# A change to a kernel

A Trainium2 kernel in Tile. Each change is traced through the code before it is run; then its result is given, and at the end why.

## The inputs

From the reference program:

~~~python
D_MODEL = 1024
BATCH = 1
SEQ = 256
DEPTH = 1
CONV_DIM = 512
CONV_GROUPS = 8
CONV_K = 3
HGRN_HEADS = 4
HGRN_DK = 128
HGRN_DV = 128
HGRN_FDIM = HGRN_HEADS * HGRN_DK
HGRN_VDIM = HGRN_HEADS * HGRN_DV
CHUNK = 32
N_BRANCH = 2
IN_COL_SIZES = (CONV_DIM, CONV_DIM, CONV_DIM,
                HGRN_FDIM, HGRN_FDIM, HGRN_FDIM, HGRN_VDIM, HGRN_VDIM,
                D_MODEL, D_MODEL)
IN_COLS = 3 * CONV_DIM + 3 * HGRN_FDIM + 2 * HGRN_VDIM + N_BRANCH * D_MODEL
N_EXPERTS = 32
TOP_K = 4
D_FF = D_MODEL
SWIGLU_ALPHA = 1.702
SWIGLU_LIMIT = 7.0
MOE_BLOCK = 256
DN_ALPHA = (2.0 * DEPTH) ** 0.25
DN_BETA = (8.0 * DEPTH) ** -0.25
LN_EPS = 1e-5
RMS_EPS = 1e-6
kernel_name = "hybrid_conv_hgrn2_moe_deepnorm_encoder"
_drawn_inputs = setup_inputs
def setup_inputs(seed: int = 0) -> dict:
    key = jax.random.key(seed)
    ks = jax.random.split(key, 20)
    f32 = jnp.float32
    def nrm(k, shape, s):
        return jax.random.normal(k, shape, f32) * s
    return {
        "x": nrm(ks[0], (BATCH, SEQ, D_MODEL), 1.0),
        "w_in": nrm(ks[1], (DEPTH, D_MODEL, IN_COLS), D_MODEL ** -0.5),
        "conv_w": nrm(ks[2], (DEPTH, CONV_K, CONV_DIM), CONV_K ** -0.5),
        "p_a": nrm(ks[3], (DEPTH, CONV_DIM, D_MODEL), CONV_DIM ** -0.5),
        "hgrn_lb_logits": nrm(ks[4], (2, DEPTH + 1, HGRN_FDIM), 0.3),
        "hgrn_norm_w": 1.0 + nrm(ks[5], (DEPTH, HGRN_VDIM), 0.02),
        "p_b": nrm(ks[6], (DEPTH, HGRN_VDIM, D_MODEL), HGRN_VDIM ** -0.5),
        "w_o": nrm(ks[7], (DEPTH, D_MODEL, D_MODEL), D_MODEL ** -0.5 * DN_BETA),
        "ln1_g": 1.0 + nrm(ks[8], (DEPTH, D_MODEL), 0.02),
        "ln1_b": nrm(ks[9], (DEPTH, D_MODEL), 0.02),
        "w_router": nrm(ks[10], (DEPTH, D_MODEL, N_EXPERTS), D_MODEL ** -0.5),
        "b_router": nrm(ks[11], (DEPTH, N_EXPERTS), 0.01),
        "w1": nrm(ks[12], (DEPTH, N_EXPERTS, D_MODEL, 2 * D_FF), D_MODEL ** -0.5),
        "b1": nrm(ks[13], (DEPTH, N_EXPERTS, 2 * D_FF), 0.01),
        "w2": nrm(ks[14], (DEPTH, N_EXPERTS, D_FF, D_MODEL), D_FF ** -0.5 * DN_BETA),
        "b2": nrm(ks[15], (DEPTH, N_EXPERTS, D_MODEL), 0.01),
        "ln2_g": 1.0 + nrm(ks[16], (DEPTH, D_MODEL), 0.02),
        "ln2_b": nrm(ks[17], (DEPTH, D_MODEL), 0.02),
    }
def setup_inputs(seed=0):
    import zlib
    import numpy as np
    out = dict(_drawn_inputs(seed))
    spreads = {}
    factors = {'hgrn_lb_logits': 5.659,
     'hgrn_norm_w': 8.0,
     'b_router': 3.28,
     'b1': 8.0,
     'b2': 8.0,
     'ln2_g': 2.857,
     'ln2_b': 2.874}
    for name, (base, spread) in spreads.items():
        noise = np.random.default_rng([zlib.crc32(name.encode()), seed]).standard_normal(out[name].shape)
        drawn = base * np.exp(spread * noise) if base else spread * noise
        out[name] = __import__('jax').numpy.asarray(drawn.astype(out[name].dtype))
    for name, factor in factors.items():
        out[name] = (out[name] * factor).astype(out[name].dtype)
    return out
~~~

## The kernel

This version passes the check below. Parts that the changes do not touch are left out, as marked.

~~~python
from contextlib import ExitStack
import concourse.bass as bass
import concourse.tile as tile
from concourse import mybir
from concourse._compat import with_exitstack
from concourse.bass import ds
from concourse.masks import make_identity
F32 = mybir.dt.float32
BF16 = mybir.dt.bfloat16
I32 = mybir.dt.int32
U32 = mybir.dt.uint32
F32R = mybir.dt.float32r
AF = mybir.ActivationFunctionType
OP = mybir.AluOpType
AX = mybir.AxisListType
P = 128
T = 256
NT = T // P
DM = 1024
NK = DM // P
CONV = 512
NH = 4
CH = 32
NCH = T // CH
NE = 32
TOPK = 4
DFF = 1024
CAP = 64
OFF = 1024.0
AHEAD = 400
NA, NB, NC_, ND = 4, 8, 4, 3
DN_ALPHA = 2.0 ** 0.25
LIMIT = 7.0
SW_ALPHA = 1.702
LN_EPS = 1e-5
RMS_EPS = 1e-6
@with_exitstack
def encoder(ctx: ExitStack, tc: tile.TileContext, x, w_in, conv_w, p_a, lbl, norm_w, p_b, w_o, ln1_g, ln1_b,
# ... lines 39 to 44 left out
    mm = nc.tensor.matmul
    H2 = 2 * P
    const = ctx.enter_context(tc.tile_pool(name="const", bufs=1))
    psum = ctx.enter_context(tc.tile_pool(name="psum", bufs=4, space=bass.MemoryType.PSUM))
    chunks_a = ctx.enter_context(tc.tile_pool(name="chunks_a", bufs=NA, side="right"))
    mix_ctx = ExitStack()
    m1 = mix_ctx.enter_context(tc.tile_pool(name="operands", bufs=1))
    sp = mix_ctx.enter_context(tc.tile_pool(name="split", bufs=3))
    m2_ctx = ExitStack()
    mp = m2_ctx.enter_context(tc.tile_pool(name="mixer", bufs=1))
    hg_ctx = ExitStack()
    hp = hg_ctx.enter_context(tc.tile_pool(name="hgrn", bufs=1, side="right"))
    def bank(tag, name):
        return psum.tile([P, 512], F32, name=name, tag=tag)
    def rows_chunk(src, k, pool=chunks_a, cuts=1):
        ck = pool.tile([P, 2048], F32, name="ck")
        if k == 1:
            nc.sync.dma_start(ck, src)
            return ck
        v, src = ck.rearrange("p (k f) -> p k f", k=k), src.rearrange("(k p) f -> p k f", p=P)
        for i in range(cuts):
            ks = slice(i * k // cuts, (i + 1) * k // cuts)
            nc.sync.dma_start(v[:, ks], src[:, ks])
        return v
    xs = const.tile([P, NT, DM], F32, name="xs")
    nc.sync.dma_start(xs[:, 0, :], x[0:P, :])
    nc.sync.dma_start(xs[:, 1, :], x[P:T, :])
    xh = m1.tile([P, NK, T], F32R, name="xh", tag="xh")
    xl = m1.tile([P, NK, T], F32R, name="xl", tag="xl")
    yah = m1.tile([P, 4, T], F32R, name="yah", tag="yah")
    yal = m1.tile([P, 4, T], F32R, name="yal", tag="yal")
    ybh = m1.tile([P, 4, T], F32R, name="ybh", tag="ybh")
    ybl = m1.tile([P, 4, T], F32R, name="ybl", tag="ybl")
    NR = 64
    rows = mp.tile([NR, P], F32, name="rows")
# ... lines 80 to 86 left out
    ident = const.tile([P, P], F32, name="ident")
    make_identity(nc, ident)
    mhalf = const.tile([P, 2], F32, name="mhalf")
    nc.vector.memset(mhalf, -0.5)
    for kk in range(NK // 2):
        tp = bank("b" if kk % 2 else "a", "tp")
        tv = tp.rearrange("p (k t) -> p k t", k=2)
        for k2 in range(2):
            for tt in range(NT):
                k = 2 * kk + k2
                nc.tensor.transpose(tv[:, k2, tt * P:(tt + 1) * P], xs[:, tt, k * P:(k + 1) * P], ident)
        ks = slice(2 * kk, 2 * kk + 2)
        nc.scalar.copy(xh[:, ks, :], tv)
        nc.vector.tensor_tensor(xl[:, ks, :], tv, xh[:, ks, :], op=OP.subtract)
    seg = mp.tile([P, 2 * T], F32, name="seg")
    nc.vector.memset(seg, 1.0)
    nc.vector.memset(seg.rearrange("p (c t) -> p c t", t=CH)[:, :, 0:1], 0.0)
    smask_f = mp.tile([P, 2, NT, CH], F32, name="smask_f")
# ... lines 105 to 111 left out
    smask = mp.tile([P, 2, NT, CH], U32, name="smask")
    nc.vector.tensor_copy(smask, smask_f)
    tri = const.tile([P, P], BF16, name="tri")
# ... lines 115 to 119 left out
    ones_sq = const.tile([P, P], BF16, name="ones_sq")
    nc.vector.memset(ones_sq, 1.0)
    iota_e = const.tile([P, NE], F32, name="iota_e")
    nc.gpsimd.iota(iota_e, pattern=[[1, NE]], base=0, channel_multiplier=0, allow_small_or_imprecise_dtypes=True)
    iota_s = const.tile([P, CAP], F32, name="iota_s")
    nc.gpsimd.iota(iota_s, pattern=[[1, CAP]], base=-int(OFF), channel_multiplier=0,
                   allow_small_or_imprecise_dtypes=True)
    ones_row = const.tile([1, P], F32, name="ones_row")
    nc.vector.memset(ones_row, 1.0)
    stack = const.tile([P, NE], F32, name="stack")
# ... lines 130 to 132 left out
    sel = const.tile([96, NE], BF16, name="sel")
# ... lines 134 to 136 left out
    cols = const.tile([P, NR], F32, name="cols")
# ... lines 138 to 142 left out
    lmax = mp.tile([P, 2, NH], F32, name="lmax")
    nc.vector.tensor_max(lmax, lg4[:, :, 0], lg4[:, :, 1])
    lex = mp.tile([P, 2, 2, NH], F32, name="lex")
# ... lines 146 to 148 left out
    lsum = mp.tile([P, 2, NH], F32, name="lsum")
    nc.vector.tensor_add(lsum, lex[:, :, 0], lex[:, :, 1])
    nc.vector.reciprocal(lsum, lsum)
    lb = mp.tile([P, 2, NH], F32, name="lb")
    nc.vector.tensor_mul(lb, lex[:, :, 0], lsum)
    oml = mp.tile([P, 2, NH], F32, name="oml")
    nc.vector.tensor_scalar(oml, lb, -1.0, 1.0, op0=OP.mult, op1=OP.add)
    def mm3(dst, st, mv, start, stop):
        for i, (a, b) in enumerate(((0, 0), (0, 1), (1, 0))):
            mm(dst, st[a], mv[b], start=start and i == 0, stop=stop and i == 2, skip_group_check=True)
    def two_parts(hi, lo, src, eng):
        nc.scalar.copy(hi, src)
        eng.tensor_tensor(lo, src, hi, op=OP.subtract)
    qT = mp.tile([P, NH, T], F32, name="qT", tag="qT")
    gwT = mp.tile([P, NH, T], F32, name="gwT")
    sg = mp.tile([P, 4, 2, 2, T], F32, name="sg")
    vm = hp.tile([P, NT, 2, 4, P], F32, name="vm")
    nc.gpsimd.memset(vm, 0.0)
    dgs = []
    for i in range(2):
        dg = hp.tile([P, NT, P], F32, name=f"dg{i}")
        nc.gpsimd.memset(dg, 0.0)
        dgs.append(dg)
    mxh = mxl = None
    op_, held = [], []
    steps = []
    later = []
    def add_step(src, shape, products, after=None, tiles=None):
        steps.append((src, shape, products, after, tiles))
    parts = {}
    def split(n):
        src, shape, _, _, tiles = steps[n]
        src = src()
        if tiles:
            hi, lo = tiles()
        else:
            hi = sp.tile([P] + shape, F32R, name="hi")
            lo = sp.tile([P] + shape, F32R, name="lo")
        nc.scalar.copy(hi, src)
        (nc.gpsimd if n % 4 == 3 else nc.vector).tensor_tensor(lo, src, hi, op=OP.subtract)
        parts[n] = (hi, lo)
    tasks = []
    def run(first, last):
        for n in range(first, last):
            if n + 2 < len(steps):
                split(n + 2)
            todo, later[:] = later[:], []
            for f in todo:
                f()
            _, _, products, after, _ = steps[n]
            products(parts.pop(n))
            if after:
                later.append(after)
            for t in list(tasks):
                if n >= t[0] and next(t[1], "end") == "end":
                    tasks.remove(t)
    def project(c0, after, natural=False):
        state = {}
        def half(h):
            def src():
                if h == 0:
                    state["ck"] = rows_chunk(w_in[:, c0:c0 + H2], NK, cuts=2 if c0 == 1536 else 1)
                return state["ck"][:, h * 4:h * 4 + 4, :]
            def products(w):
                if h == 0:
                    state["ps"] = bank("a", "pj").rearrange("p (i f) -> p i f", i=2)
                pv = state["ps"]
                for i in range(2):
                    s = slice(i * P, (i + 1) * P)
                    for k4 in range(4):
                        k = h * 4 + k4
                        st, sp_ = h == 0 and i == 0 and k4 == 0, k == NK - 1
                        if natural:
                            mm3(pv[:, i, :], (xh[:, k, s], xl[:, k, s]), (w[0][:, k4, :], w[1][:, k4, :]), st, sp_)
                        else:
                            mm3(pv[:, i, :], (w[0][:, k4, s], w[1][:, k4, s]), (xh[:, k, :], xl[:, k, :]), st, sp_)
            return src, products
        for h in range(2):
            src, products = half(h)
            add_step(src, [4, H2], products, (lambda: after(state["ps"])) if h else None)
    sig, vs, fac = {}, {}, {}
    def got_q(p):
        def f(ps):
            hs = slice(2 * p, 2 * p + 2)
            nc.scalar.activation(qT[:, hs, :], ps, AF.Sigmoid)
            later.append(lambda: nc.vector.tensor_mul(qT[:, hs, :], qT[:, hs, :], ps))
        return f
    def got_f(p, d):
        def f(ps):
            if d == 0:
                sig[p] = hp.tile([P, 2, 2, T], F32, name="s", tag="s", bufs=3)
            nc.scalar.activation(sig[p][:, d], ps, AF.Sigmoid)
        return f
    def got_i(p):
        def f(ps):
            vs[p] = hp.tile([P, NT, 2, P], F32, name="v", bufs=2)
            nc.vector.tensor_copy(vs[p], ps.rearrange("p n (h e) -> p n h e", h=2))
        return f
    def factors(p):
        s = sig[p]
        for d in range(2):
            for h2 in range(2):
                h = 2 * p + h2
                nc.vector.tensor_scalar(s[:, d, h2], s[:, d, h2], oml[:, d, h:h + 1], lb[:, d, h:h + 1], op0=OP.mult,
                                        op1=OP.add)
        yield
        lf = hp.tile([P, 2, 2, T], F32, name="lf")
        nc.scalar.activation(lf, s, AF.Ln)
        kk = hp.tile([P, 2, 2, T], F32, name="kk")
        nc.gpsimd.tensor_scalar(kk, s, -1.0, 1.0, op0=OP.mult, op1=OP.add)
        yield
        b = hp.tile([P, 2, 2 * T], F32, name="b")
        lff = lf.rearrange("p d h t -> p d (h t)")
        nc.vector.tensor_tensor_scan(b[:, 0, :], seg, lff[:, 0, :], 0.0, op0=OP.mult, op1=OP.add)
        nc.vector.tensor_tensor_scan(b[:, 1, ::-1], seg, lff[:, 1, ::-1], 0.0, op0=OP.mult, op1=OP.add)
        yield
        p0, nchk = b.ap[0], 2 * NCH
        b4 = b.rearrange("p d (c t) -> p d c t", t=CH)
        bref = bass.AP(tensor=b.tensor, offset=b.offset + CH // 2 - 1, ap=[p0, [2 * T + 1, 2], [CH, nchk], [0, CH]])
        blast = bass.AP(tensor=b.tensor, offset=b.offset + CH - 1, ap=[p0, [2 * T - CH + 1, 2], [CH, nchk], [0, CH]])
        qt = hp.tile([P, 2, 2, T], F32, name="qt")
        kt = hp.tile([P, 2, 2, T], F32, name="kt")
        kd = hp.tile([P, 2, 2, T], F32, name="kd")
        flat = lambda z: z.rearrange("p d h t -> p (d h t)")
        four = lambda z: z.rearrange("p d h (c t) -> p d (h c) t", t=CH)
        xx = hp.tile([P, 2, 2, T], F32, name="xx", tag="s", bufs=3)
        nc.vector.tensor_tensor(four(xx), b4, bref, op=OP.subtract)
        nc.gpsimd.tensor_tensor(four(kd), blast, b4, op=OP.subtract)
        yield
        qb = qT[:, None, 2 * p:2 * p + 2, :].to_broadcast([P, 2, 2, T])
        nc.scalar.activation(flat(qt), flat(xx), AF.Exp)
        yield
        nc.scalar.activation(flat(kt), flat(xx), AF.Exp, scale=-1.0)
        nc.vector.tensor_mul(qt, qt, qb)
        yield
        nc.scalar.activation(flat(kd), flat(kd), AF.Exp)
        nc.vector.tensor_mul(kt, kt, kk)
        yield
        eb, qp = lf, xx
        nc.scalar.activation(flat(eb), b.rearrange("p d t -> p (d t)"), AF.Exp)
        nc.gpsimd.tensor_tensor(kd, kd, kk, op=OP.mult)
        yield
        nc.gpsimd.tensor_tensor(qp, eb, qb, op=OP.mult)
        for c4 in range(4):
            r = slice(c4 * CH, (c4 + 1) * CH)
            nc.vector.tensor_copy(vm[r, :, :, c4, :], vs[p][r])
        fac[p] = (qt, kt, kd, qp, eb)
        yield
    def head(h):
# ... lines 298 to 301 left out
        for d in range(2):
            for tt in range(NT):
                for c4 in range(4):
                    sl = slice(tt * P + c4 * CH, tt * P + (c4 + 1) * CH)
                    mm(sc[c4 * CH:(c4 + 1) * CH, d, tt, :], kt[:, d, h2, sl], qt[:, d, h2, sl], start=True, stop=True)
        ktp = bank("b", "ktp")
# ... lines 308 to 311 left out
        cf = hp.tile([P, 2, NT, CH], F32, name="cf", bufs=2)
        nc.gpsimd.memset(cf, 0.0)
        yield
        kn = hp.tile([P, 2, NT, P], F32, name="kn", bufs=2)
        nc.scalar.copy(kn, kv4)
        nc.vector.copy_predicated(cf, smask, sc)
        for c4 in range(4):
            r = slice(c4 * CH, (c4 + 1) * CH)
            nc.vector.tensor_add(dg[r, :, r], cf[r, 0], cf[r, 1])
        yield
        S = hp.tile([P, 2, NCH, P], F32, name="S")
        for i in range(2):
            kvp = []
            for d in range(2):
                tt = i if d == 0 else 1 - i
                kvp.append(bank("b", "kvp").rearrange("p (c e) -> p c e", c=4))
                mm(kvp[d], kn[:, d, tt, :], vm[:, tt, h2, :, :], start=True, stop=True)
            yield
            for n in range(4 * i, min(4 * i + 4, NCH - 1)):
                for d in range(2):
                    step = 1 if d == 0 else -1
                    c = (0 if d == 0 else NCH - 1) + step * n
                    if n == 0:
                        nc.vector.tensor_copy(S[:, d, c + step, :], kvp[d][:, c % 4, :])
                    else:
                        last = c * CH + (CH - 1 if d == 0 else 0)
                        nc.vector.scalar_tensor_tensor(S[:, d, c + step, :], S[:, d, c, :],
                                                       eb[:, d, h2, last:last + 1], kvp[d][:, c % 4, :], op0=OP.mult,
# ... lines 340 to 342 left out
        for tt in range(NT):
            mm(o[:, tt, :], dg[:, tt, :], v[:, tt, h2, :], start=True, stop=False, skip_group_check=True)
            todo = [(d, tt * 4 + c4) for d in range(2) for c4 in range(4)
                    if (d, tt * 4 + c4) not in ((0, 0), (1, NCH - 1))]
            for d, c in todo:
                c4 = c % 4
                mm(o[c4 * CH:(c4 + 1) * CH, tt, :], qp[:, d, h2, c * CH:(c + 1) * CH], S[:, d, c, :], start=False,
                   stop=True, skip_group_check=True)
        yield
        yb = hp.tile([P, NT, P], F32, name="yb", bufs=2)
        ss = hp.tile([P, NT], F32, name="ss", bufs=2)
        for tt in range(NT):
# ... lines 355 to 357 left out
        rs = hp.tile([P, NT], F32, name="rs", bufs=2)
        nc.gpsimd.tensor_tensor(rs, ss, mhalf[:, 0:NT], op=OP.pow)
        yield
        for tt in range(NT):
# ... lines 362 to 364 left out
        for tt in range(NT):
# ... lines 366 to 372 left out
    def got_c(p):
        def f(ps):
            cz[p] = (mp.tile([P, 2, T], F32, name="cc"), mp.tile([P, 2, T + 2], F32, name="z"))
            nc.scalar.copy(cz[p][0], ps)
            nc.gpsimd.memset(cz[p][1][:, :, 0:1], 0.0)
            nc.gpsimd.memset(cz[p][1][:, :, T + 1:T + 2], 0.0)
        return f
    def got_h(p):
        def f(ps):
            cc, z = cz[p]
            nc.vector.tensor_mul(z[:, :, 1:T + 1], cc, ps)
            def conv():
                for i in range(2):
                    j = 2 * p + i
                    nc.vector.tensor_scalar(cc[:, i], z[:, i, 0:T], taps[:, 0, j:j + 1], None, op0=OP.mult)
                    for n in (1, 2):
                        nc.vector.scalar_tensor_tensor(cc[:, i], z[:, i, n:n + T], taps[:, n, j:j + 1], cc[:, i],
                                                       op0=OP.mult, op1=OP.add)
            later.append(conv)
        return f
    def got_b(p):
        def f(ps):
            cc, z = cz[p]
            nc.vector.tensor_mul(cc, cc, ps)
            later.append(lambda: two_parts(yah[:, 2 * p:2 * p + 2, :], yal[:, 2 * p:2 * p + 2, :], cc, nc.gpsimd))
        return f
    def got_g(p):
        def f(ps):
            hs = slice(2 * p, 2 * p + 2)
            nc.scalar.activation(gwT[:, hs, :], ps, AF.Sigmoid)
            def silu():
                for i in range(2):
                    h = 2 * p + i
                    nc.vector.scalar_tensor_tensor(gwT[:, h, :], gwT[:, h, :], nw[:, h:h + 1], ps[:, i, :],
                                                   op0=OP.mult, op1=OP.mult)
            later.append(silu)
        return f
    def got_gate(q, i):
        return lambda ps: nc.scalar.activation(sg[:, q, i], ps, AF.Sigmoid)
    wr = const.tile([P, NK, NE], F32, name="wr")
    br_col = mp.tile([NE, 1], F32, name="br_col")
    bsp = const.tile([96, 3 * DM], BF16, name="bsp")
    rrow = const.tile([P, 2, NE], F32, name="rrow")
    def load_small():
        nc.sync.dma_start(wr, w_r.rearrange("(k p) e -> p k e", p=P))
        nc.sync.dma_start(br_col, b_r.rearrange("a e -> e a"))
        yield
    def biases():
        for i, src in enumerate((b1[:, 0:DM], b1[:, DM:2 * DM], b2)):
            bf = mp.tile([96, DM], F32, name="bf", tag="qT")
            dst = bsp[:, i * DM:(i + 1) * DM]
            for r in range(3):
                nc.sync.dma_start(bf[r * NE:(r + 1) * NE, :], src)
            yield
            yield
            nc.scalar.copy(dst, bf)
            yield
            for r in range(1, 3):
                for q in range(r, 3):
                    s = slice(q * NE, (q + 1) * NE)
                    nc.gpsimd.tensor_tensor(bf[s], bf[s], dst[s], op=OP.subtract)
                    yield
                    nc.scalar.copy(dst[s], bf[s])
            yield
    def router_constants():
        gb = cols[:, 32:48].rearrange("p (i k) -> p k i", i=2)
        pe_ = bank("b", "pe_")
        for k in range(NK):
            g = slice(k % 4 * NE, (k % 4 + 1) * NE)
            mm(pe_[g, 0:2], wr[:, k, :], gb[:, k, :], start=k < 4, stop=k >= 4)
        yield
        nc.vector.tensor_tensor(wr, wr, g1c[:, :, None].to_broadcast([P, NK, NE]), op=OP.mult)
        rcol = mp.tile([P, 2], F32, name="rcol")
        nc.vector.tensor_copy(rcol, pe_[:, 0:2])
        nc.vector.tensor_add(rcol[0:NE, 1:2], rcol[0:NE, 1:2], br_col)
        yield
        pr_ = bank("b", "pr_")
        for i in range(2):
            mm(pr_[:, i * NE:(i + 1) * NE], rcol[:, 1 - i:2 - i].to_broadcast([P, P]), stack, start=True, stop=True)
        yield
        nc.vector.tensor_copy(rrow, pr_[:, 0:2 * NE].rearrange("p (i e) -> p i e", i=2))
        yield
    def branch(q, i):
        w, yh, yl = ((p_a, yah, yal), (p_b, ybh, ybl))[i]
        state = {}
        def src():
            if q % 2 == 0:
                branch_ck[i] = rows_chunk(w[:, q // 2 * 512:(q // 2 + 1) * 512], 4)
            return branch_ck[i][:, :, (q % 2) * H2:(q % 2 + 1) * H2]
        def products(wp):
            ps = state["ps"] = bank("a", "ab").rearrange("p (i t) -> p i t", i=2)
            for jj in range(2):
                s = slice(jj * P, (jj + 1) * P)
                for k in range(4):
                    mm3(ps[:, jj, :], (wp[0][:, k, s], wp[1][:, k, s]), (yh[:, k, :], yl[:, k, :]),
                        jj == 0 and k == 0, k == 3)
        def after():
            nc.vector.tensor_mul(sg[:, q, i], sg[:, q, i], state["ps"])
            if i:
                def mix():
                    nc.vector.tensor_tensor(sg[:, q, 0], sg[:, q, 0], sg[:, q, 1], op=OP.add)
                    two_parts(mxh[:, 2 * q:2 * q + 2, :], mxl[:, 2 * q:2 * q + 2, :], sg[:, q, 0], nc.vector)
                mix()
        add_step(src, [4, H2], products, after)
    branch_ck = {}
    def out_step(k):
        def src():
            if k % 2 == 0:
                branch_ck["o"] = rows_chunk(w_o[k * P:(k + 2) * P, :], 2)
            return branch_ck["o"][:, k % 2, :]
        def products(w):
            if k >= 4:
                held.append((k, w))
                return
            if k == 0:
                op_.extend([bank("b", f"op{tt}{i}") for i in range(2)] for tt in range(NT))
            for tt in range(NT):
                for i in range(2):
                    c, s = slice(i * 512, (i + 1) * 512), slice(tt * P, (tt + 1) * P)
                    mm3(op_[tt][i], (mxh[:, k, s], mxl[:, k, s]), (w[0][:, c], w[1][:, c]), k == 0, False)
        tiles = None
        if k >= 6:
            tags = ("yah", "yal") if k == 6 else ("ybh", "ybl")
            tiles = lambda: [m1.tile([P, 1024], F32R, name=f"wo{k}{i}", tag=t) for i, t in enumerate(tags)]
        add_step(src, [1024], products, None, tiles)
    for p in range(2):
        project(1536 + p * H2, got_q(p))
        for d in range(2):
            project(2048 + d * 512 + p * H2, got_f(p, d))
        project(3072 + p * H2, got_i(p), natural=True)
    for p in range(2):
        project(3584 + p * H2, got_g(p))
    for p in range(2):
        project(512 + p * H2, got_c(p))
        project(1024 + p * H2, got_h(p))
        project(p * H2, got_b(p))
    for q in range(4):
        for i in range(2):
            project(4096 + i * DM + q * H2, got_gate(q, i))
    n_in = len(steps)
    for q in range(4):
        for i in range(2):
            branch(q, i)
    n_br = len(steps)
    for k in range(NK):
        out_step(k)
    tasks += [[3, load_small()], [7, factors(0)], [16, head(0)], [18, head(1)], [23, factors(1)], [32, head(2)],
              [34, head(3)], [34, biases()], [44, router_constants()]]
    ENG = {mybir.EngineType.PE, mybir.EngineType.Activation, mybir.EngineType.DVE, mybir.EngineType.Pool}
    with tc.manual_schedule(engines=ENG):
        split(0)
        split(1)
        run(0, n_in)
    hg_ctx.close()
    rt = ctx.enter_context(tc.tile_pool(name="routing", bufs=1, side="right", reuse_waits="tile"))
    chunks_b = ctx.enter_context(tc.tile_pool(name="chunks_b", bufs=NB, side="right", reuse_waits="tile"))
    with tc.manual_schedule(engines=ENG):
        mxh = m1.tile([P, NK, T], F32R, name="mxh", tag="xh")
        mxl = m1.tile([P, NK, T], F32R, name="mxl", tag="xl")
        run(n_in, n_br + 4)
        assert not tasks
    m2_ctx.close()
    chunks_c = ctx.enter_context(tc.tile_pool(name="chunks_c", bufs=NC_, side="right", reuse_waits="tile"))
    run(n_br + 4, n_br + NK)
    def wo_part(tt, i, part):
        c, s = slice(i * 512, (i + 1) * 512), slice(tt * P, (tt + 1) * P)
        for k, w in part:
            mm3(op_[tt][i], (mxh[:, k, s], mxl[:, k, s]), (w[0][:, c], w[1][:, c]), False, k == NK - 1)
    def moe_tile(n):
        shape, dt, bufs = {"g": ([P, 512], F32, 1), "s": ([P, 512], F32, 2), "a": ([P, 512], F32, 1),
                           "aT": ([P, 4, P], F32, 2), "ys": ([P, 2, 512], F32, 1), "gT": ([P, 2, NT, P], F32, 2),
                           "br": ([1, 512], F32, 1), "gated": ([P, NT, 3, CAP], F32, 1), "xg": ([P, NK, 2 * CAP], F32, 2),
                           "oneh": ([P, NT, 2, CAP], F32, 2)}[n]
        return (rt if n in ("xg", "oneh") else ep).tile(shape, dt, name=n, tag=n, bufs=bufs)
    def norm_factors(stats, tag):
        mv = rt.tile([P, 2], F32, name=f"mv{tag}")
        nc.vector.bn_aggr(mv, stats)
        ve = rt.tile([P, 1], F32, name=f"ve{tag}")
        nc.vector.tensor_scalar(ve, mv[:, 1:2], LN_EPS, None, op0=OP.add)
        rs = rt.tile([P, 1], F32, name=f"rs{tag}")
        nc.gpsimd.tensor_tensor(rs, ve, mhalf[:, 0:1], op=OP.pow)
        return mv[:, 0:1], rs
    zn = xs
    msk = rt.tile([P, NT, NE], BF16, name="msk")
    mx = rt.tile([P, NT, 8], F32, name="mx")
    oh = rt.tile([P, NT * TOPK, NE], F32, name="oh")
    pos = const.tile([P, NT, NE], F32, name="pos")
    oneh0 = moe_tile("oneh")
    g0 = [None, None]
    def gather0(tt, ks=range(NK)):
        for k in ks:
            if tt == 0 and k % 4 == 0:
                g0[k // 4] = bank("b", f"g0{k}")
            mm(g0[k // 4][:, k % 4 * P:(k % 4 + 1) * P], zn[:, tt, k * P:(k + 1) * P],
               oneh0[:, tt].rearrange("p e s -> p (e s)"), start=tt == 0 and k % 4 == 0, stop=tt == 1,
               skip_group_check=True)
    def route(tt):
        hT = rt.tile([P, NK, P], F32, name="hT", tag="xg", bufs=2)
        st = rt.tile([P, 2, 6], F32, name=f"st1{tt}")
        for i in range(2):
            s = slice(i * 512, (i + 1) * 512)
            nc.vector.scalar_tensor_tensor(zn[:, tt, s], xs[:, tt, s], DN_ALPHA, op_[tt][i], op0=OP.mult, op1=OP.add)
            if i == 0:
                yield
            tp = bank("a", "htp")
            for k4 in range(4):
                k = i * 4 + k4
                nc.tensor.transpose(tp[:, k4 * P:(k4 + 1) * P], zn[:, tt, k * P:(k + 1) * P], ident)
            nc.scalar.copy(hT[:, i * 4:i * 4 + 4, :], tp.rearrange("p (k t) -> p k t", k=4))
            if i == 0:
                yield
        for i in range(2):
            nc.vector.bn_stats(st[:, i, :], zn[:, tt, i * 512:(i + 1) * 512])
        mu, rs = norm_factors(st, f"1{tt}")
        nm = rt.tile([P, 2], F32, name=f"nm{tt}")
        nc.vector.tensor_scalar(nm[:, 0:1], mu, -1.0, None, op0=OP.mult)
# ... lines 589 to 593 left out
        r4 = rt.tile([P, P], F32, name="r4")
# ... lines 595 to 599 left out
        lg = rt.tile([P, NE], F32, name="lg")
        nc.vector.scalar_tensor_tensor(lg, rrow[:, 1, :], nm[:, 0:1], lp, op0=OP.mult, op1=OP.add)
        nc.vector.scalar_tensor_tensor(lg, lg, rs, rrow[:, 0, :], op0=OP.mult, op1=OP.add)
        for i in range(2):
            s = slice(i * 512, (i + 1) * 512)
            nc.scalar.activation(zn[:, tt, s], zn[:, tt, s], AF.Identity, bias=nm[:, 1:2], scale=rs)
        ix = rt.tile([P, 8], U32, name="ix")
        nc.vector.max(mx[:, tt, :], lg)
        nc.vector.max_index(ix, mx[:, tt, :], lg)
        ixf = rt.tile([P, TOPK], F32, name="ixf")
        nc.vector.tensor_copy(ixf, ix[:, 0:TOPK])
        oht = oh[:, tt * TOPK:(tt + 1) * TOPK, :]
        nc.vector.tensor_tensor(oht, iota_e[:, None, :].to_broadcast([P, TOPK, NE]),
                                ixf[:, :, None].to_broadcast([P, TOPK, NE]), op=OP.is_equal)
        with nc.allow_low_precision("zeros and ones"):
            nc.vector.tensor_reduce(msk[:, tt, :], oht.rearrange("p k e -> p e k"), axis=AX.X, op=OP.add)
        yield
        pp = bank("a", "pp")[:, 0:NE]
        if tt:
            mm(pp, ones_sq, msk[:, 0, :], start=True, stop=False)
        mm(pp, tri, msk[:, tt, :], start=tt == 0, stop=True)
        nc.vector.tensor_copy(pos[:, tt, :], pp)
# ... lines 622 to 624 left out
    with tc.manual_schedule(engines={mybir.EngineType.PE, mybir.EngineType.DVE}):
        r0, r1 = route(0), route(1)
        wo_part(0, 0, held)
        wo_part(0, 1, held[:2])
        next(r0)
        next(r0)
        wo_part(0, 1, held[2:])
        wo_part(1, 0, held[:2])
        next(r0)
        wo_part(1, 0, held[2:3])
        next(r0)
        wo_part(1, 0, held[3:])
        next(r0)
        wo_part(1, 1, held[:3])
        next(r1)
        next(r0)
        wo_part(1, 1, held[3:])
        next(r1)
        gather0(0, range(4))
        next(r1)
        gather0(0, range(4, NK))
        for _ in range(3):
            next(r1)
        gather0(1)
    def gathered(gp, xg, kk):
        for k4 in range(4):
            k = 4 * kk + k4
            src = gp[:, k4 * P:(k4 + 1) * P]
            if kk:
                nc.scalar.activation(xg[:, k, :], src, AF.Identity, bias=b1c[:, k:k + 1], scale=g1c[:, k:k + 1])
            else:
                nc.vector.tensor_scalar(xg[:, k, :], src, g1c[:, k:k + 1], b1c[:, k:k + 1], op0=OP.mult, op1=OP.add)
    mix_ctx.close()
    ep = ctx.enter_context(tc.tile_pool(name="experts", bufs=1, reuse_waits="tile"))
    chunks_d = ctx.enter_context(tc.tile_pool(name="chunks_d", bufs=ND, side="right", reuse_waits="tile"))
    acc = ep.tile([P, NT, DM], F32, name="acc")
# ... lines 661 to 664 left out
    e4 = rt.tile([P, NT, TOPK], F32, name="e4")
    nc.vector.tensor_tensor(e4, mx[:, :, 0:TOPK], mx[:, :, 0:1].to_broadcast([P, NT, TOPK]), op=OP.subtract)
    nc.scalar.activation(e4, e4, AF.Exp)
    s4 = rt.tile([P, NT], F32, name="s4")
# ... lines 669 to 673 left out
    gt = const.tile([P, NT, NE], F32, name="gt")
    nc.vector.tensor_reduce(gt, oh.rearrange("p (n k) e -> p n e k", n=NT), axis=AX.X, op=OP.add)
    gov = const.tile([P, NT, NE], F32, name="gov")
    nc.vector.scalar_tensor_tensor(gov, pos, float(CAP) - OFF, gt, op0=OP.is_ge, op1=OP.mult)
    cnt = bank("a", "cnt")
    for tt in range(NT):
        mm(cnt[0:1, 0:NE], ones_sq[:, 0:1], msk[:, tt, :], start=tt == 0, stop=tt == NT - 1)
    over = rt.tile([1, 2], F32, name="over")
    nc.vector.tensor_reduce(over[:, 0:1], cnt[0:1, 0:NE], axis=AX.X, op=OP.max)
    nc.vector.tensor_scalar(over[:, 1:2], over[:, 0:1], float(CAP), None, op0=OP.is_gt)
    over_i = const.tile([1, 1], I32, name="over_i")
# ... lines 685 to 687 left out
    def slot():
        turn[0] += 1
        return ring[(turn[0] - 1) % len(ring)]
    def load_w1(e, pools=None):
        return [rows_chunk(w1[e, k * P:(k + 1) * P, :], 1, pools.pop(0) if pools else slot()) for k in range(NK)]
    def load_w2(e):
        return [rows_chunk(w2[e, 2 * q * P:(2 * q + 2) * P, :], 2, slot()) for q in range(4)]
    def row_b(cols_, half):
        ps = bank("b", "row_b")
        for k4 in range(4):
            k = half * 4 + k4
            mm(ps[:, k4 * P:(k4 + 1) * P], cols_[:, k:k + 1].to_broadcast([P, P]), ident, start=True, stop=True)
        return ps
    def gather(g):
        es = slice(2 * g, 2 * g + 2)
        oneh = moe_tile("oneh")
        nc.vector.tensor_tensor(oneh, iota_s[:, None, None, :].to_broadcast([P, NT, 2, CAP]),
                                pos[:, :, es, None].to_broadcast([P, NT, 2, CAP]), op=OP.is_equal)
        xg = moe_tile("xg")
        for kk in range(2):
            gp = bank("b", "gthp")
            for k4 in range(4):
                k = 4 * kk + k4
                for tt in range(NT):
                    mm(gp[:, k4 * P:(k4 + 1) * P], zn[:, tt, k * P:(k + 1) * P],
                       oneh[:, tt].rearrange("p e s -> p (e s)"), start=tt == 0, stop=tt == NT - 1)
            gathered(gp, xg, kk)
        return oneh, xg
    def scatter_weights(g, oneh):
        es = slice(2 * g, 2 * g + 2)
        gated = moe_tile("gated")
        nc.vector.tensor_tensor(gated[:, :, 0:2], oneh, gt[:, :, es, None].to_broadcast([P, NT, 2, CAP]), op=OP.mult)
        nc.vector.tensor_copy(gated[:, :, 2], gated[:, :, 0])
        tp = bank("b", "gtp").rearrange("p (o n t) -> p o n t", o=2, n=NT)
        for tt in range(NT):
            for o in range(2):
                nc.tensor.transpose(tp[:, o, tt, :], gated[:, tt, o:o + 2].rearrange("p e s -> p (e s)"), ident)
        gT = moe_tile("gT")
        nc.scalar.copy(gT, tp)
        return gT
    def swiglu(gl, ln):
        g, s, a = moe_tile("g"), moe_tile("s"), moe_tile("a")
        nc.vector.tensor_scalar(g, gl, LIMIT, None, op0=OP.min)
        nc.scalar.activation(s, g, AF.Sigmoid, scale=SW_ALPHA)
        nc.vector.tensor_scalar(a, ln, LIMIT, -LIMIT, op0=OP.min, op1=OP.max)
        nc.gpsimd.tensor_tensor(g, g, s, op=OP.mult)
        nc.vector.scalar_tensor_tensor(a, a, 1.0, g, op0=OP.add, op1=OP.mult)
        return a
    def bias_mm(dst, e, lo, n=512):
        mm(dst, sel[:, e:e + 1].to_broadcast([96, CAP]), bsp[:, lo:lo + n], start=True, stop=False)
    def first_layer(e, xg, c1):
        e2 = e % 2
# ... lines 740 to 743 left out
        for k in range(NK):
            for i in range(2):
                for ct in range(2):
                    lo = i * DFF + ct * 512
                    mm(hb[i][ct * 64:(ct + 1) * 64, :], xg[:, k, e2 * CAP:(e2 + 1) * CAP], c1[k][:, lo:lo + 512],
                       start=False, stop=k == NK - 1)
        a = swiglu(hb[0], hb[1])
        tp = bank("a", "atp")
# ... lines 752 to 756 left out
    def second_bias(e, y):
        for half in range(2):
            ct = half ^ (e % 2)
            bias_mm(y[half][ct * 64:(ct + 1) * 64, :], e, 2 * DFF + half * 512)
    def second_layer(e, y, aT, c2):
        second_bias(e, y)
        for kt in range(NK):
            hh, j = kt // 4, kt % 4
            for half in range(2):
                ct = half ^ (e % 2)
                mm(y[half][ct * 64:(ct + 1) * 64, :], aT[:, j, hh * 64:(hh + 1) * 64],
                   c2[kt // 2][:, kt % 2, half * 512:(half + 1) * 512], start=False, stop=kt == NK - 1)
    def combine(g, y, gT):
        ys = moe_tile("ys")
        for half in range(2):
            nc.scalar.copy(ys[:, half, :], y[half])
        for tt in range(NT):
            for half in range(2):
                cb = bank("b", "cb")
                mm(cb, gT[:, half, tt, :], ys[:, half, :], start=True, stop=True)
                s = slice(half * 512, (half + 1) * 512)
                if g == 0:
                    nc.vector.tensor_copy(acc[:, tt, s], cb)
                else:
                    nc.vector.tensor_add(acc[:, tt, s], acc[:, tt, s], cb)
    LAST = NE // 2 - 1
    for g in range(LAST):
# ... lines 784 to 793 left out
        if g == 4:
            for i in range(2):
                s = slice(i * 512, (i + 1) * 512)
                g_b, b_b = row_b(g1c, i), row_b(b1c, i)
                for tt in range(NT):
# ... lines 799 to 805 left out
    n_early = min(len(early), NK)
    c1b = [rows_chunk(w1[eb_, k * P:(k + 1) * P, :], 1, early.pop(0)) for k in range(n_early)]
    more = nc.values_load(over_i[0:1, 0:1], min_val=0, max_val=1)
    with tc.If(more > 0):
        with tc.For_i(0, NE, 1) as e:
            gcol = ep.tile([P, NT, 1], F32, name="gcol")
            nc.vector.tensor_copy(gcol, gov[:, :, ds(e, 1)])
            def bias(src, lo, dst):
                r = moe_tile("br")
                nc.sync.dma_start(r, src[ds(e, 1), lo:lo + 512])
                mm(dst, ones_row, r, start=True, stop=False)
            for tt in range(NT):
                hT2 = rt.tile([P, NK, P], F32, name="hT2", tag="xg", bufs=2)
                for kk in range(2):
                    tp = bank("b", "rhtp")
                    for k4 in range(4):
                        k = kk * 4 + k4
                        nc.tensor.transpose(tp[:, k4 * P:(k4 + 1) * P], zn[:, tt, k * P:(k + 1) * P], ident)
                    gathered(tp, hT2, kk)
                hb = [bank("a", f"rb{i}") for i in range(4)]
                for i in range(4):
                    bias(b1, i * 512, hb[i])
                for k in range(NK):
                    ck = rows_chunk(w1[ds(e, 1), k * P:(k + 1) * P, :].rearrange("a p f -> (a p) f"), 1)
                    for i in range(4):
                        mm(hb[i], hT2[:, k, :], ck[:, i * 512:(i + 1) * 512], start=False, stop=k == NK - 1)
                aT2 = ep.tile([P, NK, P], F32, name="aT2", tag="ys")
                for ct in range(2):
# ... lines 834 to 841 left out
                for q in range(4):
                    ck = rows_chunk(w2[ds(e, 1), 2 * q * P:(2 * q + 2) * P, :].rearrange("a p f -> (a p) f"), 2)
                    for k2 in range(2):
                        for i in range(2):
                            mm(yb[i], aT2[:, 2 * q + k2, :], ck[:, k2, i * 512:(i + 1) * 512], start=False,
                               stop=q == 3 and k2 == 1)
                for i in range(2):
                    s = slice(i * 512, (i + 1) * 512)
                    nc.vector.scalar_tensor_tensor(acc[:, tt, s], yb[i], gcol[:, tt, :], acc[:, tt, s], op0=OP.mult,
                                                   op1=OP.add)
# ... lines 852 to 857 left out
    CW = 256
    c2b = []
    src = w2[eb_].rearrange("(k p) (h f) -> p k h f", p=P, h=2)
    for c in range(2):
        for kh in range(2):
            ck = slot().tile([P, 2048], F32, name="ck").rearrange("p (k h f) -> p k h f", k=4, h=2)
            for k2 in range(2):
                for half in range(2):
                    k = kh * 4 + k2 * 2
                    nc.sync.dma_start(ck[:, 2 * k2:2 * k2 + 2, half, :],
                                      src[:, k:k + 2, half, c * CW:(c + 1) * CW])
            c2b.append(ck)
    aTa = first_layer(ea, xg, c1a)
    aTb = first_layer(eb_, xg, c1b)
    g2_b, b2_b = (slot().tile([P, 2048], F32, name="ck")[:, 0:DM] for _ in range(2))
# ... lines 873 to 876 left out
    st2 = [ep.tile([P, 4, 6], F32, name=f"st2{tt}") for tt in range(NT)]
    def last_layer(c):
        cs = slice(c * CW, (c + 1) * CW)
        for half in range(2):
            bias_mm(y[half][(1 - half) * 64:(2 - half) * 64, cs], eb_, 2 * DFF + half * 512 + c * CW, CW)
        for kt in range(NK):
            hh, j = kt // 4, kt % 4
            for half in range(2):
                ct = 1 - half
                mm(y[half][ct * 64:(ct + 1) * 64, cs], aTb[:, j, hh * 64:(hh + 1) * 64], c2b[2 * c + kt // 4][:, kt % 4, half, :],
                   start=False, stop=kt == NK - 1)
        ys = ep.tile([P, 2, CW], F32, name="ysc", tag="s", bufs=2)
        nc.scalar.copy(ys[:, 0, :], y[0][:, cs])
        nc.vector.tensor_copy(ys[:, 1, :], y[1][:, cs])
        return ys
    def last_combine(c, ys):
        cs = slice(c * CW, (c + 1) * CW)
        for tt in range(NT):
            cb = bank("b", "cbc").rearrange("p (h f) -> p h f", h=2)
            for half in range(2):
                mm(cb[:, half, :], gT[:, half, tt, :], ys[:, half, :], start=True, stop=True)
            av = acc[:, tt, :].rearrange("p (h f) -> p h f", h=2)[:, :, cs]
            nc.vector.tensor_add(av, av, cb)
            for half in range(2):
                nc.vector.bn_stats(st2[tt][:, 2 * c + half, :], av[:, half, :])
# ... lines 902 to 906 left out
    for tt, i in ((0, 0), (1, 1), (0, 1), (1, 0)):
        mu, rs = fac[tt]
        s = slice(i * 512, (i + 1) * 512)
        z = acc[:, tt, s]
        if (tt, i) == (1, 1):
            nm2 = ep.tile([P, 1], F32, name="nm2")
# ... lines 913 to 915 left out
            nc.gpsimd.tensor_tensor(z, z, b2_b[:, s], op=OP.add)
        else:
            nc.vector.scalar_tensor_tensor(z, z, mu, g2_b[:, s], op0=OP.subtract, op1=OP.mult)
            nc.vector.scalar_tensor_tensor(z, z, rs, b2_b[:, s], op0=OP.mult, op1=OP.add)
        nc.sync.dma_start(out[tt * P:(tt + 1) * P, s], z)
_INS = ["x", "w_in", "conv_w", "p_a", "hgrn_lb_logits", "hgrn_norm_w", "p_b", "w_o", "ln1_g", "ln1_b",
        "w_router", "b_router", "w1", "b1", "w2", "b2", "ln2_g", "ln2_b"]
_OUTS = [((1, 256, 1024), "float32")]
def kernel(**inputs):
# ... lines 925 to 928 left out
    from concourse.bass_utils import run_bass_kernel_spmd as _run
    nc = _bacc.Bacc("TRN2", target_bir_lowering=False, num_devices=1, dynamic_dma_scratch_size=1024)
    arrays, args = {}, []
    for name in _INS:
        a = _np.ascontiguousarray(inputs[name])
        arrays[f"in_{name}_dram"] = a
        args.append(nc.dram_tensor(f"in_{name}_dram", a.shape, _mybir.dt.from_np(a.dtype), kind="ExternalInput").ap())
    for i, (shape, dtype) in enumerate(_OUTS):
        dt = _mybir.dt.from_np(_np.dtype(dtype))
        args.append(nc.dram_tensor(f"out_{i}_dram", shape, dt, kind="ExternalOutput").ap())
# ... lines 939 to 944 left out
~~~

## The check

Each version is built for the chip and then run in the instruction-level simulator with its race detector on. The run must end, and the outputs must be finite and agree with the reference within bounds. A version can fail by a data race, a semaphore race, a deadlock, NaN or inf, wrong values, a read of memory that it has not written, or a refusal by the build. The simulator fills memory that was never written with NaN and refuses most reads of bytes that still belong to an earlier tile. Tile gives a tile its slot at its first write; tiles of one tag take their slots in the order in which the code first writes them, while other ready work may be reordered; a deadlock over slots is found when the kernel is built.

## Change 1, to the kernel above

~~~diff
--- before.py
+++ after.py
@@ -516,17 +516,18 @@
     n_br = len(steps)
     for k in range(NK):
         out_step(k)
-    tasks += [[3, load_small()], [7, factors(0)], [16, head(0)], [18, head(1)], [23, factors(1)], [32, head(2)],
-              [34, head(3)], [34, biases()], [44, router_constants()]]
+    tasks += [[3, load_small()], [7, factors(0)], [16, head(0)], [18, head(1)], [16, factors(1)], [25, head(2)],
+              [27, head(3)], [34, biases()], [44, router_constants()]]
     ENG = {mybir.EngineType.PE, mybir.EngineType.Activation, mybir.EngineType.DVE, mybir.EngineType.Pool}
     with tc.manual_schedule(engines=ENG):
         split(0)
         split(1)
-        run(0, n_in)
+        run(0, 39)
     hg_ctx.close()
     rt = ctx.enter_context(tc.tile_pool(name="routing", bufs=1, side="right", reuse_waits="tile"))
     chunks_b = ctx.enter_context(tc.tile_pool(name="chunks_b", bufs=NB, side="right", reuse_waits="tile"))
     with tc.manual_schedule(engines=ENG):
+        run(39, n_in)
         mxh = m1.tile([P, NK, T], F32R, name="mxh", tag="xh")
         mxl = m1.tile([P, NK, T], F32R, name="mxl", tag="xl")
         run(n_in, n_br + 4)
~~~

### Trace

1. The diff, hunk by hunk.
   - Task starts: `factors(1)` goes from 23 to 16, `head(2)` from 32 to 25, `head(3)` from 34 to 27. This touches when the `hp` tiles (`lf`, `kk`, `b`, `qt`, `kt`, `kd`, tag "s") are rewritten. `head(0)` stays at 16 and `head(1)` at 18.
   - `run(0, n_in)` becomes `run(0, 39)`, and `hg_ctx.close()` follows step 38 instead of the last input step.
   - `run(39, n_in)` is added after `rt` and `chunks_b` open, before `mxh` and `mxl` are made.

2. Step numbers. Each `project` adds two steps. For p=0: q 0-1, f 2-5, i 6-7. For p=1: q 8-9, f 10-13, i 14-15. Then g 16-19, conv 20-31, gates 32-47. So `n_in` is 48, `n_br` is 56, and the last index is 63. `39` falls inside the gate projections, between the two halves of q=1, i=1 (steps 38 and 39).

3. Does the split at 39 lose state? `parts`, `later`, `steps` and `state` are closures. Step 38 already calls `split(40)`, and step 39 calls `split(41)`. The gates use `sg` (mp), `sp`, `chunks_a` and the PSUM tag "a", none of which belong to `hp`. The suspicion closes on `run`, whose range is plain.

4. Are the inputs of `factors(1)` ready at step 16? `got_f(1, 1)` is appended to `later` at step 13 and runs in step 14. `got_i(1)` is appended at step 15 and runs in step 16, before the task loop. `sig[1]` and `vs[1]` exist. `got_q(1)` finishes by step 11. Ready.

5. Trips of `factors(1)`, one per step: 16 scales `s`; 17 `lf`, `kk`; 18 `b`; 19 `xx`, `kd`; 20 `qt`; 21 `kt`; 22 `kd`; 23 `eb`; 24 `fac[1]`. `head(2)` at 25 therefore finds `fac[1]`.

6. Which slots does it take? `hp` has `bufs=1`, so `lf = hp.tile([P, 2, 2, T], F32, name="lf")` has one slot, first written by `nc.scalar.activation(lf, s, AF.Ln)` at step 17. Who still holds the earlier `lf`? `eb, qp = lf, xx` makes `lf` of p=0 the `eb` in `fac[0]`, which heads 0 and 1 read in `eb[:, d, h2, last:last + 1]`.

7. Trips of `head(0)`: 16 scores and `ktp`; 17 `kn`, `cf`, `dg`; 18 `kvp` for i=0; 19 the first possible `S` updates with `eb`. `head(1)` starts at 18: `kn` copy at 19, `kvp` at 20, `eb` reads at 21 or later. Unprinted yields could only delay these. The code at step 17 thus asks for the slot while all reads of the old `eb` by both heads are still to be written.

8. Can the reads be issued ahead of the write? The block is `tc.manual_schedule(engines=ENG)` with Activation, DVE, PE and Pool, which as used here takes those engines in code order. The Ln sits on Activation at step 17. The `eb` reads of `head(1)` need `kvp` from PE, which needs `kn` from `nc.scalar.copy(kn, kv4)` on Activation at step 19, behind the Ln. The Trainium skill's PSUM page states that the ScalarE queue is strict FIFO.
   The cycle is: Ln waits for release of the old `lf`; the release waits for the `eb` reads of `head(1)`; they wait for `kvp`; it waits for `kn`; `kn` waits behind the Ln.

9. Is the passing order free of it? There the Ln falls at step 24. `head(1)`, from 18, reaches its `S` updates at 21 to 23, so all `eb` reads precede the Ln. The old start of 23 fits that single slot; 16 does not.

10. The other single slots. `kk` at 17: its last p=0 reader is the `kd` multiply of `factors(0)` at step 14, so it is free. `b`: last read at 14, free. `kd` at 19: `head(1)` seems to consume it at 18, though the transposes are left out. `qt` at 20 and `kt` at 21: the scores of `head(1)` read them at 18, free. Tag "s" has three slots: `sig[0]`, `sig[1]`, `xx` of p=0; the new `xx` takes the slot of `sig[0]`, last read at step 8. `vm`, written at 24, is a lasting tile, so reads of p=0 by `kvp` are ordinary dependencies; `head(1)` finishes them by about 22.

11. Closing at 39: `head(3)` gets steps 27 to 38, twelve calls, against fourteen steps before. About eight yields are printed, the rest left out, so whether every `hp` use ends in time is not fully shown. It looks likely and is not needed.

12. Weighing. The `lf` slot cycle holds on every schedule, given code order on Activation, and shows while slots are assigned, before any value is computed. The forecast is a deadlock over the one `lf` slot, found at build, with the early pool close only a possible second fault.

Verdict before the run: it deadlocks (chance of passing: 4 in 100).

### Result

The version deadlocked.

~~~text
DeadlockException: Deadlock detected!
Tile bf_1679 (needed by I-1680, InstDMACopy from kernel.py::425) is waiting for a slot of tag 'qT' of pool 'mixer' (bufs=1); all of that tag's slots are held by qT_181.
Tile lf_818 (needed by I-819, InstActivation from kernel.py::256) is waiting for a slot of tag 'lf' (without tag= or offset=, a tile's tag is its name) of pool 'hgrn' (bufs=1); all of that tag's slots are held by lf_487.
Tile ck_1245 (needed by I-1246, InstDMACopy from kernel.py::67) is waiting for a slot of tag 'ck' (without tag= or offset=, a tile's tag is its name) of pool 'chunks_a' (bufs=4); all of that tag's slots are held by ck_1025, ck_1124, ck_822, ck_937.
If the tiles on a line above must be live at the same time, raise bufs= for their tag or give some of them another tag.
  line 940, in kernel: with _tile.TileContext(nc) as tc:
~~~

## Trying a fix

Step 8 found this cycle: `lf_818` is the step-17 Ln output and `lf_487` the `eb` of heads 0 and 1. `bf_1679` and `ck_1245` only queue behind it. A second `lf` slot keeps the early start; delaying `factors(1)` would crowd the close.

~~~diff
--- before.py
+++ after.py
@@ -253,5 +253,5 @@
                                         op1=OP.add)
         yield
-        lf = hp.tile([P, 2, 2, T], F32, name="lf")
+        lf = hp.tile([P, 2, 2, T], F32, name="lf", bufs=2)
         nc.scalar.activation(lf, s, AF.Ln)
         kk = hp.tile([P, 2, 2, T], F32, name="kk")
~~~

Only two `lf` tiles are ever made, so neither Ln waits for a slot. The slot adds 4 KiB per partition: the printed `hgrn` tiles rise from about 62 to 66 KiB, while `chunks_b` alone takes 64 KiB in that place and `routing` over 10 more, so space should hold. Tag "s" and the other single slots that step 10 lists are free in code order. The main risk is that `head(3)` has left-out yields beyond its twelve calls before the close. Chance of passing: 83 in 100.

The patched version passed the check.

The run confirms that a second `lf` slot breaks the deadlock, and that the close after step 38 with these starts passes; it was not run on a chip. The patch cures the fault, keeps the whole change and costs 4 KiB per partition. The forecast's "from about 62 to 66 KiB" is wrong: the printed tiles total about 65, then 69. That `kd` is free rests on left-out transposes.

## Why change 1 failed

A new tile takes its slot at its first write, and an in-order engine holds that write ahead of everything coded later on it. So, where the tag has a single slot, every read of the older tile must be coded earlier, or not depend on the write. That `manual_schedule` keeps code order is inferred from this result. Before the change, `[23, factors(1)]` put the Ln at step 24, after the printed `eb` reads of both heads, so the wait for the slot could be met.

On a chip. The build stops while the instructions are being ordered, so no program exists and nothing reaches a chip.

The trace in hindsight. The forecast of a deadlock was right. Steps 6 to 8 decided it: the single slot, the alias `eb`, and the `kn` copy behind the Ln. Step 8 is sound but incomplete: on DVE the scans of step 18 read the new `lf` and stand before every `eb` read of heads 0 and 1, which closes a second loop.

Step 11 is false in "About eight yields are printed": `head` prints five, executed six times because one stands in a two-trip loop. Its twelve calls and fourteen steps recount correctly.

Steps 7, 9, 10 and 11 lean on left-out lines of `head`, and step 8 on a guess that code order is kept. That closing the pool after step 38 does no harm here is shown by the patched version, which keeps that close and passes; whether every `hp` use ends in time is not shown by it.

To carry over. When a generator is started earlier under a manual schedule, list its tiles, with their aliases, whose slots may all be held when a new one is first written. Check that every read that must end before a slot is free is coded before that write, or does not depend on it, through data or through the order of an engine.
